# A change to a kernel

A Trainium2 kernel in raw Bass. Each change is traced through the code before it is run; then its result is given, and at the end why.

## The inputs

From the reference program:

~~~python
D_MODEL = 1024
BATCH = 1
SEQ = 256
DEPTH = 2
CHUNK = 64
N_MIXERS = 2
N_A_LAYERS = (DEPTH + 1) // 2
N_B_LAYERS = DEPTH // 2
EPS = 1e-6
RET_HEADS = 4
RET_QK_DIM = D_MODEL // RET_HEADS
RET_V_DIM = 2 * RET_QK_DIM
RET_V_WIDTH = RET_HEADS * RET_V_DIM
RET_IN_WIDTH = 2 * D_MODEL + 2 * RET_V_WIDTH
ROPE_BASE = 10000.0
SGU_BLOCK = 128
SGU_GROUPS = 8
SGU_FFN = 6 * D_MODEL
SGU_HALF = SGU_FFN // 2
SGU_GROUP_DIM = SGU_HALF // SGU_GROUPS
PEER_HEADS = 8
PEER_NKEYS = 128
PEER_EXPERTS = PEER_NKEYS * PEER_NKEYS
PEER_KEY_DIM = 256
PEER_HALF = PEER_KEY_DIM // 2
PEER_TOPK = 16
PEER_TOKEN_BLOCK = 128
DEPTH_2 = 1
MEM_LEN = 256
ATT_WIDTH = D_MODEL // 2
HEAD_DIM = 64
N_ATT_HEADS = ATT_WIDTH // HEAD_DIM
CONV_WIDTH = D_MODEL - ATT_WIDTH
CONV_K = 3
DILATED_PATTERNS = ((128, 1), (512, 4), (2048, 16))
N_MEM_HEADS = 4
MEM_HEAD_DIM = D_MODEL // N_MEM_HEADS
D_FF = 4 * D_MODEL
NORM_EPS = 1e-6
NEG_INF = -1e30
IN_COLS = 3 * ATT_WIDTH + 3 * CONV_WIDTH
def setup_inputs(seed=0):
    out = dict(first_inputs(seed))
    for name, value in second_inputs(seed + 1).items():
        if name != "x":
            out[name + "_2"] = value
    return out
def setup_inputs(seed=0):
    import zlib
    import numpy as np
    out = dict(_drawn_inputs(seed))
    spreads = {}
    factors = {'sgu_b_in': 4.619,
     'sgu_ln_g': 4.043,
     'sgu_ln_b': 7.774,
     'g_mix_2': 3.757,
     'g_attn_out_2': 8.0,
     'g_conv_out_2': 8.0,
     'g_xattn_2': 8.0,
     'g_mem_2': 8.0,
     'g_mlp_2': 4.993,
     'g_final_2': 2.736}
    for name, (base, spread) in spreads.items():
        noise = np.random.default_rng([zlib.crc32(name.encode()), seed]).standard_normal(out[name].shape)
        drawn = base * np.exp(spread * noise) if base else spread * noise
        out[name] = __import__('jax').numpy.asarray(drawn.astype(out[name].dtype))
    for name, factor in factors.items():
        out[name] = (out[name] * factor).astype(out[name].dtype)
    return out
~~~

## The kernel

This version passes the check below. Parts that the changes do not touch are left out, as marked.

~~~python
import collections
from contextlib import ExitStack
import numpy as np
import concourse.bass as bass
from concourse import mybir
F32 = mybir.dt.float32
F32R = mybir.dt.float32r
BF16 = mybir.dt.bfloat16
I32 = mybir.dt.int32
U32 = mybir.dt.uint32
ALU = mybir.AluOpType
ACT = mybir.ActivationFunctionType
AX_X = mybir.AxisListType.X
P = 128
D = 1024
S = 256
TT = S // P
KD = D // P
# ... lines 19 to 21 left out
RET_QK = D // RET_HEADS
# ... lines 23 to 83 left out
    at, before, held = [], [], {}
# ... lines 85 to 96 left out
MODS = [(0, 1), (0, 0), (1, 0), (1, 1), (0, 2), (0, 3), (0, 4), (0, 5), (1, 2), (1, 3), (1, 4), (1, 5)]
MOD = {name: v for v, name in enumerate(MODS)}
STAGED = (6 * [[("arena", 20480), ("arena", 21504), ("mod", 4), ("mod", 5)]])[2:] + 2 * [[("arena", 20480), ("arena", 21504), ("arena", 17920), ("arena", 18944)]] \
    + 2 * [[("arena", 24576), ("mod", 4), ("mod", 5)]] + [[("arena", 24576), ("mod", 5)], [("arena", 21504), ("arena", 22528), ("arena", 23552)]]
SUMMED = [0, 1, 2, 3, 4, 5, 3, 3, 4, 5]
def ada_places():
    place, before, held = [], [], {}
    for v, allowed in enumerate(STAGED):
        free = sorted(allowed, key=lambda a: held.get(a, -1))
        for k in range(KD):
            place.append(free[k % len(free)])
            before.append(held.get(place[-1]))
            held[place[-1]] = v * KD + k
    return place, before
RET_ADAS = [(0, 0)] + 3 * [(1, 1)] + 6 * [(2, 2)] + [(2, 2), (2, 1)]
# ... lines 112 to 117 stand in the diff
    out = [("ret_in", c) for c in range(11)] + [("ret_y", 0), ("ret_y", 1), ("ret_in", 11), ("ret_y", 2), ("ret_y", 3)] + [("ret_out", c) for c in range(2)]
    out += [("query", 0, c) for c in range(4)] + [("peer", 0, t) for t in range(TT)]
    out += [("sgu_v", c) for c in range(6)] + [("sgu_u", c) for c in range(6)] + [("sgu_out", c) for c in range(2)]
# ... lines 121 to 126 left out
def small_in_order():
    def turned(n):
        return [("hT", n, t, g) for t, g in (sorted(ALL, key=lambda p: p[1]) if n in BY_HALVES else ALL)]
    def mods(*vs):
        return [("mod", v, half) for v in vs for half in range(2)]
# ... lines 132 to 149 left out
def two_blocks(nc, w, out):
    MATS = matrices(w)
    blocks, first_block_of = [], {}
    for name, ap, kt, ns in MATS:
        inner = len(ns) if name == ("w_out",) else 1
        for n in ns:
            first_block_of[name + (n,)] = len(blocks) + (n if inner > 1 else ns.index(n) * (kt // BK))
        places = [(n, kb) for n in ns for kb in k_order(name, kt)]
        for n, kb in sorted(places, key=lambda place: place[1]) if inner > 1 else places:
            blocks.append(ap[n, kb].rearrange("p (k n) -> p k n", k=BK))
    SUM = sums_in_order()
    SMALL = small_in_order()
# ... lines 162 to 192 left out
    with ExitStack() as ctx:
        def sb(name, shape, dt=F32):
            return ctx.enter_context(nc.sbuf_tensor(name, shape, dt))
        def sem(name):
            return ctx.enter_context(nc.semaphore(name))
        mod_base = (nc.sbuf_base + 31) // 32 * 32
        mod = sb("mod", [P, 2, 3, D])
        ring_base = (nc.sbuf_base + 31) // 32 * 32
        ring = sb("ring", [P, R, BK, BN])
        arena_base = (nc.sbuf_base + 31) // 32 * 32
        ARENA = 25600
        arena = sb("arena", [P, ARENA])
# ... lines 205 to 216 stand in the diff
        ms = sb("ms", [P, TT])
        eps = sb("eps", [P, 2])
        root = sb("root", [P, TT])
        rstd = sb("rstd", [P, TT])
        hp = [sb("head_even", [P, 8]), sb("head_odd", [P, 8])]
        hs = hp[0]
        col = sb("col", [P, 89])
        first_cols = sb("first_cols", [P, 2, KD])
        def at(name, offset, *shape, dt=F32):
            assert offset + int(np.prod(shape)) <= ARENA, name
            return nc.alloc_sbuf_tensor_at(name, [P, *shape], dt, offset=arena_base + 4 * offset)[:]
        hT_high, hT_low = at("hT_high", 0, KD, S, dt=F32R), at("hT_low", 2048, KD, S, dt=F32R)
# ... lines 229 to 234 stand in the diff
        r_ygT = (at("r_yg_high", 4096, 16, S, dt=F32R), at("r_yg_low", 8192, 16, S, dt=F32R))
        r_v, r_h, r_g = at("r_v", 8192, TT, 2048), at("r_h", 4096, TT, D), at("r_g", 12288, TT, 2048)
# ... lines 237 to 240 left out
        early_raw = [at("early_scores", 6144, BK, BN), nc.alloc_sbuf_tensor_at("early_mod", [P, BK, BN], F32, offset=mod_base + 12288)[:]]
        early_low = [at("early_scores_low", 6144, BK, BN, dt=F32R), nc.alloc_sbuf_tensor_at("early_mod_low", [P, BK, BN], F32R, offset=mod_base + 12288)[:]]
# ... lines 243 to 246 left out
        high_rows = [nc.alloc_sbuf_tensor_at(f"uv_high{i}", [P, 2, D], F32, offset=high_base + 8192 * (2 + i))[:] for i in range(2)]
        uv_rows = arena_rows + high_rows + [spare[:]]
        p_h = nc.alloc_sbuf_tensor_at("p_h", [P, TT, D], F32, offset=gain_base)[:]
# ... lines 250 to 265 left out
        s_stats = nc.alloc_sbuf_tensor_at("s_stats", [P, TT, 6, 6], F32, offset=junk_base)[:]
        s_mean = nc.alloc_sbuf_tensor_at("s_mean", [P, TT, 2], F32, offset=junk_base + 4 * 72)[:]
        m_h = nc.alloc_sbuf_tensor_at("m_h", [P, TT, D], F32, offset=mod_base)[:]
        m_kT = nc.alloc_sbuf_tensor_at("m_kT", [P, KD, S], F32, offset=mod_base + 8192)[:]
        m_v = nc.alloc_sbuf_tensor_at("m_v", [P, TT, D], F32, offset=mod_base)[:]
        m_row_gain = nc.alloc_sbuf_tensor_at("m_row_gain", [P, D], F32, offset=mod_base + 8192)[:]
# ... lines 272 to 284 left out
        part, ss_last = ms, hp[1][:, 0:TT]
        final_gain, mix_gain, x_gain, f_gain, out_gain = gain[:, 0, :], mod[:, 1, 1, :], gain[:, 1, :], gain[:, 0, :], gain[:, 1, :]
# ... lines 287 to 294 left out
        small_ready = sem("small_ready")
# ... lines 296 to 302 left out
        c_ready, ones_ready = sem("c_ready"), sem("ones_ready")
        x_ready, root_ready, h_ready = sem("x_ready"), sem("root_ready"), sem("h_ready")
        first_in = [sem(f"first_in{k}") for k in range(KD)]
# ... lines 306 to 311 stand in the diff
        scores_ready = sem("scores_ready")
        y_sq, y_ms, y_root, yg_ready = sem("y_sq"), sem("y_ms"), sem("y_root"), sem("yg_ready")
        keys_in = sem("keys_in")
# ... lines 315 to 336 left out
            def did(ins, signal=step, value=None):
                if signal is step:
                    count[0] += 1
                    value = count[0]
                ins.then_inc(signal, 1)
                pending[signal.name] = (signal, value)
# ... lines 343 to 357 left out
        def taken_small(name):
            i = SMALL[name]
# ... lines 360 to 362 left out
        def small_of(name):
            return small[SMALL[name] % 2]
# ... lines 365 to 375 left out
        def summed(v):
            return mod[:, SUMMED[v - 2] // 3, SUMMED[v - 2] % 3, :]
# ... lines 378 to 381 left out
        for after, count in zip((25, 25, 26, 27, 28, 29), RET_LATER):
# ... lines 383 to 394 left out
        def load_ada(eng, j):
            (l, part), k, old = MODS[2 + j // KD], j % KD, ADA_BEFORE[j]
            if old is not None:
                eng.wait_ge(ada_used, old + (1 if old % KD == KD - 1 else 2))
# ... lines 399 to 404 left out
            eng.dma_start(ada_rows[ADA_AT[j]], w["ada_w"][l, k * P:(k + 1) * P, part * D:(part + 1) * D]).then_inc(ada_landed[j][0], 16)
        def mod_of(v):
            l, part = MODS[v]
# ... lines 408 to 412 left out
        def half(g):
            return slice(g * 512, (g + 1) * 512)
        def wait_mod(eng, v):
            for half in range(2):
                eng.wait_ge(*taken_small(("mod", v, half)))
# ... lines 418 to 450 left out
        def _(pool):
            def load_gain(dst, row, signal):
                pool.dma_start(dst, bc(row.rearrange("(a d) -> a d", a=1), [P, D])).then_inc(signal, 16)
            def gathers(l):
                for s in range(TT * PICKS):
# ... lines 456 to 459 left out
                    if s == OPEN_AT:
                        pool.wait_ge(small_ready, SMALL[("scores", l, 3, TT - 1)] + 1)
# ... lines 462 to 500 left out
            def load_gain_and_bias(v):
                l, part = MODS[v]
# ... lines 503 to 507 left out
                if v > 2:
                    pool.wait_ge(ada_used, KD * (v - 3) + 1)
                if v == 8:
                    pool.wait_ge(bias_zero, 2)
                pool.dma_start(bias_row[0:1, :], w["ada_b"][l:l + 1, part * D:(part + 1) * D]).then_inc(bias_in, 16)
# ... lines 513 to 539 left out
        def _(pe):
# ... lines 541 to 543 left out
            def open_small(name):
                i = SMALL[name]
                if i >= 2:
                    pe.wait_ge(small_taken[i % 2], i // 2)
            def split(i):
                if i in low_by_pool:
                    pe.wait_ge(w_low_pool, low_by_pool.index(i) + 1)
                else:
                    pe.wait_ge(w_low, low_by_dve.index(i) + 1)
# ... lines 553 to 585 left out
            def columns_product(name, mat, n, rhs, kt=KD, before=None, parts=None, during=None, tiles=range(4)):
# ... lines 587 to 590 left out
                for kb in parts:
# ... lines 592 to 595 left out
                    for nt in tiles:
                        if during and kb == parts[0]:
                            during(nt)
                        for k in range(BK):
                            kk = kb * BK + k
                            n_tile = slice(nt * P, (nt + 1) * P)
# ... lines 602 to 607 left out
            def first_columns_product():
# ... lines 609 to 611 left out
                for kb in range(2):
                    i = first_block_of[name] + kb
                    high, low = ring_high[:, high_at[i]], raw_lows[raw_at[i]]
                    for term, (a, b) in enumerate(((high, hT[0]), (high, hT[1]), (low, hT[0]))):
# ... lines 616 to 619 left out
                        for k in range(BK):
# ... lines 621 to 623 left out
                            for nt in range(4):
                                n_tile = slice(nt * P, (nt + 1) * P)
                                mm = nc.tensor.matmul(acc[:, nt // 2, nt % 2 * S:(nt % 2 + 1) * S], a[:, k, n_tile], b[:, kk, :],
                                                      start=(kk == 0 and nt % 2 == 0 and term == 0), stop=(kk == KD - 1 and term == 2),
# ... lines 628 to 633 stand in the diff
                    name = ("mod", v, half)
                    open_small(name)
                    nc.tensor.matmul(small_of(name)[:, :], ones[:], rows[:, half * 512:(half + 1) * 512],
                                     start=True, stop=True).then_inc(small_ready, 1)
            def sum_first_columns(v):
                pe.wait_ge(first_used, KD + v)
                name = ("first_mod", v)
                open_small(name)
                for f in range(KD):
                    mm = nc.tensor.matmul(small_of(name)[:, f:f + 1], first_rows[KD - 1][:, 1 - v, f * P:(f + 1) * P], ones[:, 0:1],
                                          start=True, stop=True)
                mm.then_inc(small_ready, 1)
            def keep_running(name, count):
                open_small(name)
                for _ in range(count):
                    nc.tensor.matmul(small_of(name)[:, :].rearrange("p (a b) -> p a b", b=P), ident[:],
                                     ones[:].unsqueeze(1).broadcast_to([P, 4, P]), start=True, stop=True)
            def keep_warm(name, count):
                open_sum(name)
                for _ in range(count):
                    nc.tensor.matmul(sum_of(name)[:, 0, :].rearrange("p (a b) -> p a b", b=P), ident[:],
                                     ones[:].unsqueeze(1).broadcast_to([P, 4, P]), start=True, stop=True)
            def turn_group(n, h, t, g):
                pe.wait_ge(h_ready, h_count(n, t, g))
                name = ("hT", n, t, g)
                open_small(name)
                for k in range(4):
                    mm = nc.tensor.transpose(small_of(name)[:, k * P:(k + 1) * P],
                                             h[:, t, (4 * g + k) * P:(4 * g + k + 1) * P], ident[:])
                mm.then_inc(small_ready, 1)
# ... lines 664 to 693 left out
            def retention():
# ... lines 695 to 697 left out
                def attend(h):
# ... lines 699 to 702 left out
                    open_small(name)
                    sc = small_of(name)
                    for jt in range(TT):
                        o = sc[:, 0:S] if jt == 0 else sc[:, S:S + P]
                        for half in range(2):
                            mm = nc.tensor.matmul(o, r_kT[:, 2 * h + half, jt * P:(jt + 1) * P],
                                                  r_qT[:, 2 * h + half, jt * P:S], start=(half == 0), stop=(half == 1))
                    mm.then_inc(small_ready, 1)
# ... lines 711 to 721 left out
                def turn_head(h):
                    pe.wait_ge(yg_ready, h + 1)
                    for b in (2 * h, 2 * h + 1):
                        name = ("ygT", b)
                        open_small(name)
                        for q in range(4):
                            t, f = q % 2, 2 * b + q // 2
                            mm = nc.tensor.transpose(small_of(name)[:, q * P:(q + 1) * P], r_g[:, t, f * P:(f + 1) * P], ident[:])
                        mm.then_inc(small_ready, 1)
# ... lines 731 to 754 left out
            def peer(l):
# ... lines 756 to 797 left out
                def scores(c):
                    pe.wait_ge(keys_in, 16 * (l + 1))
                    pe.wait_ge(*taken_sum(("query", l, c)))
                    for t in range(TT):
# ... lines 802 to 806 left out
                        mm.then_inc(small_ready, 1)
# ... lines 808 to 825 left out
                for t in range(TT):
                    open_small(("scores", l, 0, t))
                    head_scores(small_of(("scores", l, 0, t)), t, (0, 1) if t else (1,)).then_inc(small_ready, 1)
                columns_product(("query", l, 1), ("query", l), 1, hT, parts=(0,), tiles=(1, 2, 3))
                columns_product(("query", l, 1), ("query", l), 1, hT, parts=(1,))
                def between(s):
                    if s in PIECES:
                        piece = PIECES.index(s) + 8
# ... lines 834 to 838 left out
                    if s == TAKE_AT[3] + 4:
                        sum_mod(7 + 4 * l)
                    if l == 0 and s in SUM_AT:
                        if SUM_AT[s] == 3:
                            pe.wait_ge(mod_gain_used, 1)
                        sum_mod(SUM_AT[s])
                    if l == 1 and s in MEM_AT:
                        turn_rows(6, m_h, (MEM_AT.index(s),))
# ... lines 847 to 850 left out
                    if s in TILE_AT:
                        if l == 1:
                            pe.wait_ge(kv_taken, 4)
                        step = TILE_AT.index(s)
# ... lines 855 to 861 left out
                for i in range(UNITS):
# ... lines 863 to 867 left out
                    for k in range(h * TOPK, (h + 1) * TOPK):
# ... lines 869 to 875 left out
                        for half in range(2):
                            mm = nc.tensor.matmul(acc[:, half, :], p_diag[:, n % DIAGS, :], v[:, half * 512:(half + 1) * 512],
                                                  start=(k == 0), stop=(k == PICKS - 1))
                            if s == TT * PICKS - 1 and half == 0:
# ... lines 880 to 884 left out
            def memory_block(c, kb):
# ... lines 886 to 892 left out
                for k in range(BK):
                    kk = kb * BK + k
                    if c < 2:
                        for nt in range(4):
                            n_tile = slice(nt * P, (nt + 1) * P)
# ... lines 898 to 908 left out
            def sgu():
                turn_rows(2, p_h, (1,))
# ... lines 911 to 917 stand in the diff
                    for q in range(2):
                        f = 2 * b + q
                        for t in range(TT):
                            mm = nc.tensor.matmul(small_of(name)[:, q * S + t * P:q * S + (t + 1) * P],
                                                  s_v[:, t, f * P:(f + 1) * P], s_wsT[:, f // (CU // GROUPS), :],
                                                  start=True, stop=True)
                    mm.then_inc(small_ready, 1)
                def mix_next(kb):
                    for b in (2 * kb + 2, 2 * kb + 3):
                        if b < CU // 2:
# ... lines 928 to 936 stand in the diff
                        mix(1)
                    columns_product(("sgu_u", c), ("sgu_u",), c, hT)
                rows_product(("sgu_out", 0), ("sgu_out",), 0, s_us, CU, mix_next)
                rows_product(("sgu_out", 1), ("sgu_out",), 1, s_us, CU, lambda kb: sum_mod(10) if kb == 2 else None, apart=2)
            def softmax_turned(tag, h, blocks_of):
                name = (tag + "T", h)
                open_small(name)
                for q, src in enumerate(blocks_of):
                    mm = nc.tensor.transpose(small_of(name)[:, q * P:(q + 1) * P], src, ident[:])
                mm.then_inc(small_ready, 1)
            def hybrid():
# ... lines 948 to 963 left out
                def att_out(b):
# ... lines 965 to 967 left out
                    open_small(name)
                    for j in range(2):
                        h, pT = 2 * b + j, b_pT[b % 2][:, j, :]
                        o = [small_of(name)[:, (2 * t + j) * HD:(2 * t + j + 1) * HD] for t in range(TT)]
# ... lines 972 to 975 left out
                    mm.then_inc(small_ready, 1)
# ... lines 977 to 1000 left out
                for t in range(TT):
                    pe.wait_ge(arow_ready, t + 1)
                    name = ("att_rows", t)
                    open_small(name)
                    for q in range(4):
                        mm = nc.tensor.transpose(small_of(name)[:, q * P:(q + 1) * P], b_att[:, t, q * P:(q + 1) * P], ident[:])
                    mm.then_inc(small_ready, 1)
# ... lines 1008 to 1011 left out
                for c in range(2):
                    open_sum(("w_out", c))
                    for t in range(TT):
                        if c == 0 and t == 1:
                            pe.wait_ge(sq_ready, 1)
                            open_small(("conv_sq",))
                            for q in range(4):
                                mm = nc.tensor.matmul(small_of(("conv_sq",))[:, 0:S], ones[:], b_sq[:, q, :], start=(q == 0), stop=(q == 3))
                            mm.then_inc(small_ready, 1)
# ... lines 1021 to 1030 left out
            def memory():
# ... lines 1032 to 1043 left out
                def attend(h):
                    pe.wait_ge(*taken_small(("mattT", h)))
                    name = ("matto", h)
                    open_small(name)
                    for e in range(2):
                        for m in range(2):
                            mm = nc.tensor.matmul(small_of(name)[:, e * S:(e + 1) * S],
                                                  m_v[:, m, h * S + e * P:h * S + (e + 1) * P], n_pT[:, h % 2, m, :],
                                                  start=(m == 0), stop=(m == 1))
                    mm.then_inc(small_ready, 1)
# ... lines 1054 to 1081 left out
                rows_product(("o_mem", 1), ("o_mem",), 1, n_oT, KD, first_half)
            def mlp():
                for c in range(8):
# ... lines 1085 to 1091 stand in the diff
            sum_first_columns(0)
            sum_first_columns(1)
            retention()
# ... lines 1095 to 1101 left out
        def _(dve):
# ... lines 1103 to 1106 left out
            def lows(upto):
                while split_blocks[0] <= upto:
                    i = split_blocks[0]
                    if i not in low_by_pool:
                        dve.wait_ge(w_high, i + 1)
                        did(V.tensor_tensor(raw_lows[raw_at[i]], raws[raw_at[i]], ring_high[:, high_at[i]].bitcast(F32), ALU.subtract),
                            w_low, low_by_dve.index(i) + 1)
                    split_blocks[0] += 1
            lowered = [0]
            def low_of(dst, high, full, name=None, signal=(dve_step, None)):
                lowered[0] += 1
                dve.wait_ge(t_high, lowered[0])
                did(V.tensor_tensor(dst, full, high.bitcast(F32), ALU.subtract), *(taken_small(name) if name else signal))
            def lows_hT(n, groups=ALL):
                for t, g in groups:
                    name = ("hT", n, t, g)
                    place = (slice(None), slice(4 * g, 4 * g + 4), slice(t * P, (t + 1) * P))
                    low_of(hT_low[place], hT_high[place], small_of(name)[:, :].rearrange("p (k t) -> p k t", t=P), name)
            ada_done, scaled = [0], [0]
# ... lines 1126 to 1131 stand in the diff
                        dve.wait_ge(bias_in, 16 * (v - 1))
                    if j:
                        dve.wait_ge(ada_used, j)
                    if k == KD - 1 and v > 7:
                        dve.wait_ge(small_ready, SMALL[("mod", v - 1, 1)] + 1)
                    did(V.scalar_tensor_tensor(out=summed(v) if k == KD - 1 else rows, in0=rows, scalar=col[:, k:k + 1], in1=ada_rows[ADA_AT[j - 1]] if k else bias_row,
                                               op0=ALU.mult, op1=ALU.add), ada_used, j + 1)
# ... lines 1139 to 1150 left out
            def scale_row(v):
                scaled[0] += 1
                dve.wait_ge(mod_gain_in, 16 * scaled[0])
                for half in range(2):
                    name, part = ("mod", v, half), slice(half * 512, (half + 1) * 512)
                    dve.wait_ge(small_ready, SMALL[name] + 1)
                    did(V.scalar_tensor_tensor(out=mod_of(v)[:, part], in0=small_of(name)[:, :], scalar=1.0, in1=mod_gain[:, part],
# ... lines 1158 to 1160 left out
            def norm(n, src, dst, scale, shift=None, shift_mod=None, begun=False):
# ... lines 1162 to 1176 left out
                for t, g in ALL:
                    if n == 6:
                        ins = V.scalar_tensor_tensor(out=dst[:, t, half(g)], in0=src[:, t, half(g)], scalar=rstd[:, t:t + 1], in1=scale[:, half(g)],
                                                     op0=ALU.mult, op1=ALU.mult)
                    else:
                        ins = V.scalar_tensor_tensor(out=dst[:, t, half(g)], in0=dst[:, t, half(g)], scalar=rstd[:, t:t + 1], in1=shift[:, half(g)],
                                                     op0=ALU.mult, op1=ALU.add)
                    did(ins, h_ready, h_count(n, t, g))
            def finish_tile(n, t, h, shift):
# ... lines 1186 to 1188 left out
                for g in range(2):
                    did(V.scalar_tensor_tensor(out=h[:, t, half(g)], in0=h[:, t, half(g)], scalar=rstd[:, t:t + 1], in1=shift[:, half(g)],
# ... lines 1191 to 1214 left out
            def product_by_halves(n, name, g, scale):
                dve.wait_ge(sum_ready, SUM[name] + 1)
                for t in range(TT):
                    xc = x[:, t, half(g)]
# ... lines 1219 to 1222 left out
                    did(V.tensor_tensor(b_h[:, t, half(g)], xc, scale[:, half(g)], ALU.mult), h_ready, h_count(n, t, g))
# ... lines 1224 to 1238 left out
            def first_modulations():
# ... lines 1240 to 1261 left out
                for v in range(2):
                    name = ("first_mod", v)
                    dve.wait_ge(small_ready, SMALL[name] + 1)
# ... lines 1265 to 1315 left out
            def retention():
                def decayed(h):
                    name = ("ret_s", h)
                    dve.wait_ge(small_ready, SMALL[name] + 1)
# ... lines 1320 to 1598 left out
            def sgu():
# ... lines 1600 to 1617 left out
                def mixed(b):
                    name = ("mixed", b)
                    dve.wait_ge(small_ready, SMALL[name] + 1)
# ... lines 1621 to 1678 left out
            def hybrid():
                def att_max(b):
                    name, stat = ("att", b), b_stat[:, b % 2]
                    dve.wait_ge(sum_ready, SUM[name] + 1)
                    for t in range(TT):
                        part, keys = slice(t * P, t * P + (t + 1) * P), (t + 1) * P
# ... lines 1685 to 1696 left out
                def att_take(b):
                    name, split_heads = ("atto", b), dict(t=TT, j=2)
                    dve.wait_ge(small_ready, SMALL[name] + 1)
# ... lines 1700 to 1751 left out
                dve.wait_ge(small_ready, SMALL[name] + 1)
# ... lines 1753 to 1771 left out
            def memory():
# ... lines 1773 to 1796 left out
                for h in range(0, MEM_HEADS, 2):
# ... lines 1798 to 1805 left out
                    for g in (h, h + 1):
                        name = ("matto", g)
                        low_of(n_oT[1][:, 2 * g:2 * g + 2, :].rearrange("p e t -> p (e t)"),
                               n_oT[0][:, 2 * g:2 * g + 2, :].rearrange("p e t -> p (e t)"), small_of(name)[:, :], name)
# ... lines 1810 to 1817 left out
            def mlp():
# ... lines 1819 to 1831 left out
                def add_scaled(c, t):
                    name, xc = ("down", c), x[:, t, half(c)]
# ... lines 1834 to 1843 left out
                for t in range(TT):
                    one = slice(t, t + 1)
# ... lines 1846 to 1850 left out
                    dve.wait_ge(root_ready, norm_count(9, t))
                    did(V.reciprocal(ss[:, one], root[:, one]))
                    settle()
                    did(V.tensor_scalar(f_out[:, t, :], f_out[:, t, :], ss[:, one], None, ALU.mult))
                    settle()
                    dve.sem_inc(out_ready, 1)
            did(V.memset(ones[:], 1.0), ones_ready, 1)
            did(V.memset(eps[:], EPS), ones_ready, 2)
            did(V.memset(bias_row, 0.0), bias_zero, 1)
            first_modulations()
            retention()
            peer(0)
# ... lines 1863 to 1868 left out
        def _(act):
# ... lines 1870 to 1872 left out
            def highs(upto):
                while split_blocks[0] <= upto:
# ... lines 1875 to 1878 left out
                    did(A.activation(ring_high[:, high_at[i]], raws[raw_at[i]], ACT.Copy), w_high, i + 1)
                    split_blocks[0] += 1
            raised = [0]
            def high_of(dst, full):
                raised[0] += 1
                did(A.activation(dst, full, ACT.Copy), t_high, raised[0])
# ... lines 1885 to 1897 left out
            def first_half_root(n):
# ... lines 1899 to 1902 left out
                did(A.activation(part[:], ss[:], ACT.Identity, scale=1.0 / D, bias=eps[:, 0:1]))
                settle()
            def last_half_root(n, t):
                one = slice(t, t + 1)
                act.wait_ge(x_ready, norm_count(n, t))
                square(x[:, t, 512:D], ss_last[:, one])
                did(A.activation(root[:, one], ss_last[:, one], ACT.Sqrt, scale=1.0 / D, bias=part[:, one]), root_ready, norm_count(n, t))
            def tile_root(n, t):
                one = slice(t, t + 1)
# ... lines 1912 to 1915 left out
            def last_tile_root(l):
                n, one = (5 if l else 2), slice(1, 2)
# ... lines 1918 to 1920 left out
                did(A.activation(part[:, one], ss[:, one], ACT.Identity, scale=1.0 / D, bias=eps[:, 0:1]))
# ... lines 1922 to 1924 left out
            def final_tile_square(t):
                one = slice(t, t + 1)
                act.wait_ge(final_rows, t + 1)
                did(A.activation(junk[:], b_h[:, t, :], ACT.Square, accum_out=ss_last[:, one]), final_sq, t + 1)
            def final_tile_root(t):
                one = slice(t, t + 1)
# ... lines 1931 to 1933 left out
            def take_hT(n, groups=ALL):
                for t, g in groups:
                    name = ("hT", n, t, g)
                    act.wait_ge(small_ready, SMALL[name] + 1)
                    high_of(hT_high[:, 4 * g:4 * g + 4, t * P:(t + 1) * P],
                            small_of(name)[:, :].rearrange("p (k t) -> p k t", t=P))
            def take_first_tile(n):
                for g in range(2):
                    name = ("hT", n, 0, g)
                    take_small(name, p_hT[:, 4 * g:4 * g + 4, :], small_of(name)[:, :].rearrange("p (k t) -> p k t", t=P))
            def take_small(name, dst, src):
                act.wait_ge(small_ready, SMALL[name] + 1)
                did(A.activation(dst, src, ACT.Copy), *taken_small(name))
            def take_sum(name, dst, func=ACT.Copy):
                act.wait_ge(sum_ready, SUM[name] + 1)
# ... lines 1949 to 1954 stand in the diff
                    take_small(name, mod_of(v)[:, half * 512:(half + 1) * 512], small_of(name)[:, :])
            def retention():
# ... lines 1957 to 1966 left out
                def yg_high(h):
                    for b in (2 * h, 2 * h + 1):
                        act.wait_ge(small_ready, SMALL[("ygT", b)] + 1)
                        high_of(r_ygT[0][:, 2 * b:2 * b + 2, :].rearrange("p f t -> p (f t)"), small_of(("ygT", b))[:, :])
# ... lines 1971 to 1984 left out
                for c in range(4):
                    if c == 3:
                        root_table()
                        head_root(0)
                        head_root(1)
# ... lines 1990 to 1996 stand in the diff
                head_root(3)
                yg_high(1)
                highs(first + 2)
# ... lines 2000 to 2005 stand in the diff
                first_half_root(1)
                load_keys(0)
# ... lines 2008 to 2013 left out
            def peer(l):
# ... lines 2015 to 2020 left out
                def take_scores(c):
                    for t in range(TT):
                        name = ("scores", l, c, t)
                        heads = slice(0 if c or t else S, 512)
                        take_small(name, p_s[:, c, t, heads], small_of(name)[:, heads])
                first = query_first[l]
                act.wait_ge(head_ready, l + 1)
                did(A.activation(p_qT[:, 0, 0:2, 0:P], sum_of(("query", l, 1))[:, 0, 0:S].rearrange("p (a t) -> p a t", t=P), ACT.Copy), head_taken, l + 1)
# ... lines 2029 to 2031 left out
                did(A.activation(p_s[:, 0, 0, 0:S], sum_of(("query", l, 1))[:, 1, 0:S], ACT.Copy), first_copied, l + 1)
                highs(first + 3)
                act.wait_ge(query_head, l + 1)
                did(A.activation(p_qT[:, 0, 0:2, :].rearrange("p a t -> p (a t)"), sum_of(("query", l, 0))[:, 0, :], ACT.Copy))
                act.wait_ge(sum_ready, SUM[("query", l, 0)] + 1)
                did(A.activation(p_qT[:, 0, 2:4, :].rearrange("p a t -> p (a t)"), sum_of(("query", l, 0))[:, 1, :], ACT.Copy),
# ... lines 2038 to 2042 left out
                for i in range(UNITS):
                    if l == 1 and i - KV_UNIT in (2, 4, 6, 8):
# ... lines 2045 to 2047 left out
                        did(A.activation(dst, pair[kv_pair][:, :, :], ACT.Copy), kv_taken, c + 1)
                    for k in range(TOPK):
# ... lines 2050 to 2057 left out
                        did(A.activation(p_w[:, d:d + 1], p_act[:, d:d + 1], ACT.Copy, scale=p_gate[:, s % PICKS:s % PICKS + 1]))
# ... lines 2059 to 2061 left out
                        did(A.activation(p_diag[:, n % DIAGS, :], ident[:], ACT.Copy, scale=p_w[:, d:d + 1]), diag_ready, n + 1)
# ... lines 2063 to 2073 left out
                        if s == TAKE_AT[3] + 6:
                            take_mod(7 + 4 * l)
                        if l == 0 and s - 2 in SUM_AT:
                            take_mod(SUM_AT[s - 2])
                        if l == 1 and k == 10 and KV_UNIT <= i < KV_UNIT + 8:
                            highs(kv_first + i - KV_UNIT + 2)
                        if l == 1 and s - 2 in MEM_AT:
                            t = MEM_AT.index(s - 2)
# ... lines 2082 to 2092 left out
                    final_tile_square(1)
                    final_tile_root(1)
                take_hT(2 if l == 0 else 5, ((1, 0), (1, 1)))
# ... lines 2096 to 2117 stand in the diff
                    for q in range(4):
                        f = 4 * c + q
                        did(A.activation(s_u[:, f, :], sum_of(name)[:, q // 2, q % 2 * S:(q % 2 + 1) * S], ACT.Gelu_apprx_tanh,
# ... lines 2121 to 2139 left out
            def hybrid():
# ... lines 2141 to 2148 left out
                def take_turned(b):
                    for j in range(2):
                        name = ("attT", 2 * b + j)
                        take_small(name, b_pT[b % 2][:, j, :], small_of(name)[:, 0:384])
# ... lines 2153 to 2170 left out
                for tap, dst in ((1, b_sq), (2, b_tap)):
                    for q in range(4):
                        did(A.activation(dst[:, q, :], b_uT[:, q, tap:tap + S], ACT.Copy,
# ... lines 2174 to 2184 left out
                for t in range(TT):
                    act.wait_ge(small_ready, SMALL[("att_rows", t)] + 1)
                    high_of(b_mT[0][:, 0:4, t * P:(t + 1) * P], small_of(("att_rows", t))[:, :].rearrange("p (k t) -> p k t", t=P))
# ... lines 2188 to 2194 left out
            def memory():
# ... lines 2196 to 2205 left out
                def turned_and_out(h):
                    for g in (h, h + 1):
                        take_small(("mattT", g), n_pT[:, g % 2, :, :].rearrange("p m t -> p (m t)"), small_of(("mattT", g))[:, :])
                    for g in (h, h + 1):
                        act.wait_ge(small_ready, SMALL[("matto", g)] + 1)
                        high_of(n_oT[0][:, 2 * g:2 * g + 2, :].rearrange("p e t -> p (e t)"), small_of(("matto", g))[:, :])
# ... lines 2212 to 2244 left out
                highs(block_after(("down",), 1))
                for t in range(TT):
                    last_half_root(9, t)
# ... lines 2248 to 2253 stand in the diff
                square(x[:, t, :], ss[:, t:t + 1])
            did(A.activation(root[:], ss[:], ACT.Sqrt, scale=1.0 / D, bias=eps[:, 0:1]), root_ready, 1)
            settle()
# ... lines 2257 to 2259 left out
            for t, g in ALL:
                did(A.activation(r_h[:, t, half(g)], x[:, t, half(g)], ACT.Copy, scale=rstd[:, t:t + 1]), h_ready, h_count(0, t, g))
            for t, g in ALL:
                name = ("hT", 0, t, g)
                take_small(name, r_xT[:, 4 * g:4 * g + 4, t * P:(t + 1) * P], small_of(name)[:, :].rearrange("p (k t) -> p k t", t=P))
# ... lines 2265 to 2279 left out
def shape_constants():
# ... lines 2281 to 2294 left out
    half = RET_QK // 2
    inv_freq = (1.0 / (f(ROPE_BASE) ** (np.arange(half, dtype=f) / f(half)))).astype(f)
# ... lines 2297 to 2331 left out
~~~

## The check

Each version is built for the chip and then run in the instruction-level simulator with its race detector on. The run must end, and the outputs must be finite and agree with the reference within bounds. A version can fail by a data race, a semaphore race, a deadlock, NaN or inf, wrong values, a read of memory that it has not written, or a refusal by the build. The simulator fills memory that was never written with NaN and refuses most reads of bytes that still belong to an earlier tile. The race detector takes semaphore waits and drains, with what follows from them, as order. Queue order serves between TensorE's matmuls and transposes, except in the row-tile case below; on another engine it does not order a compute instruction's write after an earlier compute instruction's read, whatever the distance. It also counts as data races, when nothing orders them, two engines on one PSUM bank and 32-partition quadrant, reads included; two matmuls from different row tiles of one tiling mode into one bank and quadrant; and two Pool instructions in which different Q7 cores both read or both write the same 16 partitions, the cores being counted from each operand's start partition. A wait on an engine's compute instruction covers its earlier compute instructions. Most reads of SBUF or PSUM bytes last written under another tensor's name are refused, padding included.

## Change 1, to the kernel above

~~~diff
--- before.py
+++ after.py
@@ -112,6 +112,8 @@
 RET_LATER = (1, 1, 2, 2, 2, 3)
 SUM_AT = {66: 2, 74: 3}
 FILL = {2: 4, 5: 7}
+SPLIT_SUMS = (4, 5, 6, 8, 9)
+LOW_LATER = 3
 def numbered(names):
     return {name: i for i, name in enumerate(names)}
 def sums_in_order():
@@ -205,12 +207,15 @@
         ring_low = nc.alloc_sbuf_tensor_at("ring_low", [P, R, BK, BN], F32R, offset=ring_base)
         high_base = (nc.sbuf_base + 31) // 32 * 32
         ring_high = sb("ring_high", [P, RH, BK, BN], F32R)
+        spare_base = (nc.sbuf_base + 31) // 32 * 32
         spare = sb("spare", [P, 2, D])
         x = sb("x", [P, TT, D])
         gain_base = (nc.sbuf_base + 31) // 32 * 32
         gain = sb("gain", [P, 2, D])
         ident = sb("ident", [P, P])
+        ones_base = (nc.sbuf_base + 31) // 32 * 32
         ones = sb("ones", [P, P])
+        ones_round = nc.alloc_sbuf_tensor_at("ones_round", [P, P], F32R, offset=ones_base)
         junk_base = (nc.sbuf_base + 31) // 32 * 32
         junk = sb("junk", [P, D], BF16)
         ss = sb("ss", [P, TT])
@@ -229,6 +234,8 @@
         hT = (hT_high, hT_low)
         first_rows = [at(f"first{k}", (8192 + 2048 * k) if k < 7 else 2048, 2, D) for k in range(KD)]
         ada_rows = {a: mod[:, a[1] // 3, a[1] % 3, :] if a[0] == "mod" else at(f"ada{a[1]}", a[1], D) for a in sorted(set(ADA_AT))}
+        mod_low = nc.alloc_sbuf_tensor_at("mod_low", [P, 2, 3, D], F32R, offset=mod_base)
+        row_high = nc.alloc_sbuf_tensor_at("row_high", [P, 2, D], F32R, offset=spare_base)
         mod_gain, bias_row = gain[:, 0, :], gain[:, 1, :]
         r_xT, r_full = at("r_xT", 6144, KD, S), at("r_full", 4096, KD, S)
         r_qT, r_kT = at("r_qT", 4096, KD, S), at("r_kT", 6144, KD, S)
@@ -306,6 +313,7 @@
         first_used, rstd_ready, first_cols_ready, first_low = sem("first_used"), sem("rstd_ready"), sem("first_cols_ready"), sem("first_low")
         ada_in = {a: sem(f"ada_in_{a[0]}{a[1]}") for a in ada_rows}
         ada_used, bias_zero = sem("ada_used"), sem("bias_zero")
+        row_high_ready, row_low_ready, ones_rounded = sem("row_high_ready"), sem("row_low_ready"), sem("ones_rounded")
         mod_gain_in, mod_gain_used = sem("mod_gain_in"), sem("mod_gain_used")
         kv_ready, kv_taken, mem_gain_in = sem("kv_ready"), sem("kv_taken"), sem("mem_gain_in")
         rope_ang, rope_raw, rope_ready = sem("rope_ang"), sem("rope_raw"), sem("rope_ready")
@@ -628,6 +636,18 @@
                                                       skip_group_check=True)
                     mm.then_inc(sum_ready if kb else w_used, 1)
             def sum_mod(v):
+                if v in SPLIT_SUMS:
+                    n = SPLIT_SUMS.index(v)
+                    place = SUMMED[v - 2]
+                    pe.wait_ge(row_high_ready, n + 1)
+                    pe.wait_ge(row_low_ready, n + 1)
+                    for half in range(2):
+                        name, part = ("mod", v, half), slice(half * 512, (half + 1) * 512)
+                        open_small(name)
+                        nc.tensor.matmul(small_of(name)[:, :], ones_round[:], row_high[:, n % 2, part], start=True, stop=False)
+                        nc.tensor.matmul(small_of(name)[:, :], ones_round[:], mod_low[:, place // 3, place % 3, part],
+                                         start=False, stop=True).then_inc(small_ready, 1)
+                    return
                 pe.wait_ge(ada_used, (v - 1) * KD)
                 rows = summed(v)
                 for half in range(2):
@@ -911,7 +931,6 @@
                 second_tile(2, ("sgu_v", 0), ("sgu_v",), 6)
                 for c in range(1, 6):
                     rows_product(("sgu_v", c), ("sgu_v",), 6 + c, hT, KD)
-                sum_mod(8)
                 def mix(b):
                     name = ("mixed", b)
                     open_small(name)
@@ -928,9 +947,10 @@
                             mix(b)
                     pe.wait_ge(us_done, 2 * kb + 2)
                 for c in range(6):
-                    if c == 3:
+                    if c == 1:
+                        sum_mod(8)
+                    if c == 5:
                         sum_mod(9)
-                    if c == 5:
                         pe.wait_ge(v_ready, TT)
                         pe.wait_ge(ws_zero, 1)
                         mix(0)
@@ -1085,7 +1105,7 @@
                     columns_product(("up", c), ("up",), c, hT, before=parts_of_hT(8), during=None if c else turn_late(8, b_h))
                 for c in range(2):
                     rows_product(("down", c), ("down",), c, f_a, 32, lambda kb: pe.wait_ge(a_low, kb + 1), apart=2 * c)
-            pe.wait_ge(ones_ready, 2)
+            pe.wait_ge(ones_rounded, 1)
             pe.wait_ge(cst_in, 16)
             turn_rows(0, r_h)
             keep_running(("first_mod", 0), 4)
@@ -1126,6 +1146,11 @@
             def adas(count):
                 for j in range(ada_done[0], ada_done[0] + count):
                     v, k = 2 + j // KD, j % KD
+                    if k == LOW_LATER and v - 1 in SPLIT_SUMS:
+                        n, place = SPLIT_SUMS.index(v - 1), SUMMED[v - 3]
+                        dve.wait_ge(row_high_ready, n + 1)
+                        did(V.tensor_tensor(mod_low[:, place // 3, place % 3, :], mod[:, place // 3, place % 3, :], row_high[:, n % 2, :].bitcast(F32), ALU.subtract),
+                            row_low_ready, n + 1)
                     rows = ada_rows[ADA_AT[j]]
                     dve.wait_ge(*ada_landed[j])
                     if k == 0:
@@ -1949,6 +1974,12 @@
                 did(A.activation(dst, sum_of(name)[:, :, :], func), *taken_sum(name))
             def columns(t):
                 return t.rearrange("p (a b) t -> p a (b t)", b=2)
+            def row_split(v):
+                n, place = SPLIT_SUMS.index(v), SUMMED[v - 2]
+                if n >= 2:
+                    act.wait_ge(small_ready, SMALL[("mod", SPLIT_SUMS[n - 2], 1)] + 1)
+                act.wait_ge(ada_used, (v - 1) * KD)
+                did(A.activation(row_high[:, n % 2, :], mod[:, place // 3, place % 3, :], ACT.Copy), row_high_ready, n + 1)
             def take_mod(v):
                 for half in range(2):
                     name = ("mod", v, half)
@@ -1990,7 +2021,11 @@
                         take_mod(4)
                         highs(first)
                         yg_high(0)
+                    if c == 1:
+                        row_split(4)
                     highs(block_after(("ret_in",), 8 + c))
+                    if c == 2:
+                        row_split(5)
                     take_sum(("ret_in", 8 + c), r_g[:, :, c * 512:(c + 1) * 512], ACT.Silu)
                 root_table()
                 head_root(2)
@@ -2000,6 +2035,7 @@
                 yg_high(2)
                 highs(first + 3)
                 yg_high(3)
+                row_split(6)
                 highs(first + 4)
                 take_mod(5)
                 highs(query_first[0] + 1)
@@ -2096,22 +2132,26 @@
                 act.wait_ge(uv_used, TT * PICKS * (l + 1))
             def sgu():
                 for c in range(6):
+                    if c == 5:
+                        row_split(8)
                     highs(block_after(("sgu_v",), 6 + c))
                     act.wait_ge(v_raw, c + 1)
                     vc = s_v[:, :, c * BN:(c + 1) * BN]
                     did(A.activation(vc, vc, ACT.Gelu_apprx_tanh), v_gelu, c + 1)
-                take_mod(8)
                 def us_high(b):
                     act.wait_ge(us_ready, b + 1)
                     high_of(s_us[0][:, 2 * b:2 * b + 2, :], s_t[:, 4 + 2 * (b % 2):6 + 2 * (b % 2), :])
                 for c in range(6):
                     name = ("sgu_u", c)
                     if c == 5:
+                        take_mod(9)
                         for b in range(2):
                             us_high(b)
                     highs(block_after(("sgu_u",), c) - (c == 5))
-                    if c == 3:
-                        take_mod(9)
+                    if c == 1:
+                        take_mod(8)
+                    if c == 2:
+                        row_split(9)
                     act.wait_ge(sum_ready, SUM[name] + 1)
                     if c == 3:
                         act.wait_ge(v_gained, TT)
@@ -2248,6 +2288,7 @@
             act.wait_ge(c_in, 16)
             act.wait_ge(ones_ready, 2)
             did(A.activation(col[:, 0:KD], col[:, 0:KD], ACT.Silu), c_ready, 1)
+            did(A.activation(ones_round[:], ones[:], ACT.Copy), ones_rounded, 1)
             root_table()
             act.wait_ge(x_in, 16)
             for t in range(TT):
~~~

### Trace

1. Hunks in order.
   - Constants: `SPLIT_SUMS`, `LOW_LATER`.
   - Memory: `spare_base` is noted. `ones_round` [P,128] F32R is placed at `ones_base`. `mod_low` F32R is placed over `mod`, and `row_high` [P,2,D] F32R over `spare`.
   - Semaphores: three added.
   - PE `sum_mod`: two F32R matmuls per half for v in 4, 5, 6, 8, 9.
   - PE `sgu`: `sum_mod(8)` moves to c==1 and `sum_mod(9)` to c==5.
   - PE start: it waits on `ones_rounded` in place of `ones_ready`.
   - DVE `adas`: a subtraction into `mod_low` at k==3 of the following v.
   - ACT: `row_split` is defined and called for 4, 5, 6, 8, 9, and `take_mod(8)` and `take_mod(9)` move.
   - ACT start: a Copy writes `ones_round` from `ones`.

2. Space. `ones_base`, `spare_base` and `mod_base` are each `sbuf_base` rounded up to 32 just before the matching `sb`. The aliases take no bytes. `ones` is 512 bytes per partition, `spare` 8192 and `mod` 24576; the aliases have equal sizes. Three semaphores are added to a total that cannot be formed from the printed lines.

3. Operand rules. The split matmul has `ones_round` (F32R, K=128, M=128) and `row_high[:, n % 2, part]` (F32R, N=512). The output is 512 fp32, one bank. Both operands are rounded by an ACT or DVE write with F32R output. The first has start=True and the second start=False, stop=True, into the same bytes. Legal, and the group clears its bits first.

4. Indices by hand. `SUMMED[v-2]` gives 4→place 2, 5→3, 6→4, 8→3, 9→3. `row_high` slots for n=0..4 are 0, 1, 0, 1, 0.
   In `adas`, v=5, k=3 gives v-1=4, n=0 and `SUMMED[v - 3]`=SUMMED[2]=2, which agrees. v=10 gives v-1=9, n=4 and SUMMED[7]=3, which agrees.

5. Can a slot be overwritten while PE or DVE still reads it? Slot 0 is rewritten for v=6 (n=2) after `small_ready` passes `("mod", 4, 1)`. That matmul follows PE's wait on `row_low_ready` >= 1, which covers DVE's read of `row_high`. v=8 waits on 5 and v=9 on 6. Closed.

6. Place 3 serves both v=8 and v=9. The final accumulation for v=9 (k=7, v>7) waits for `SMALL[("mod", 8, 1)] + 1`, so PE has read `mod_low` for 8. ACT's read for 8 is ordered by `row_high_ready`, which DVE waits on before the in-place subtraction. The write for v=9 under `mod` comes later and is what ACT reads. Closed.

7. Could the new waits form a cycle? ACT `row_split(4)` sits at c==1 of the last four `ret_in` chunks and needs `ada_used` 24. DVE's low for 4 is at v=5, k=3, that is j=27, after 24 accumulations. `ada_used` 24 is signalled by j=23, before that DVE wait, so this pair makes no cycle.
   `row_split(6)` waits for the small sum of 4, and DVE's low for 6 falls at v=7, k=3. The calls of `adas(count)` and the place of `sum_mod(6)` are left out.
   In `sgu`, `row_split(8)` precedes the last `v_gelu`. PE reaches `sum_mod(8)` after `("sgu_u", 0)`, and ACT takes it at c==1. `row_split(9)` at c==2 precedes PE's `sum_mod(9)` at c==5, and ACT's `take_mod(9)` comes at c==5, before `us_high`. The relative small order 8, 9, mixed is unchanged. No cycle is visible.

8. `spare` is the last entry of `uv_rows`. `row_high` for 6 must be consumed before the gathers of `peer(0)` write it, and for 8 it must come after the last reads of those gathers. `act.wait_ge(uv_used, TT * PICKS * (l + 1))` stands at the end of ACT's peer, before `sgu`, which closes the second. For the first, the gather lines and the call for 6 are left out, so it stays open.

9. The bytes of `ones`: who wrote them last, under which name? DVE writes `V.memset(ones[:], 1.0)` as `ones`. ACT waits `ones_ready` 2 and runs `A.activation(ones_round[:], ones[:], ACT.Copy)`, which covers the same 128 columns on all partitions under the name `ones_round`. It signals `ones_rounded`. PE opens with `pe.wait_ge(ones_rounded, 1)`, so all PE reads follow this write. The value stays 1.0 and no race exists.

10. Which PE reads still say `ones`? `keep_running(("first_mod", 0), 4)` reads `ones[:].unsqueeze(1).broadcast_to([P, 4, P])`. `sum_first_columns` reads `ones[:, 0:1]`. The unsplit `sum_mod` reads `ones[:]`, for v=2, 3, 7, 10, 11. The `conv_sq` product reads it too.
   Does any line rewrite `ones` as `ones` after the Copy? The memset is earlier, being what ACT waited for, and no printed line writes it again. The check refuses most reads of bytes last written under another tensor's name, and every one of these reads is such a read. Elsewhere rounded bytes are read under the name that wrote them: `ring_high[...]​.bitcast(F32)`, `high.bitcast(F32)`, and `row_high[:, n % 2, :].bitcast(F32)` in the new line. The reads of `ones` got no such treatment.

11. The same question for `mod` and `spare`. After DVE writes `mod_low`, the PE reads it as `mod_low`, and later sums write `mod` again before reading. `row_high` is read only as `row_high`, and gathers rewrite `spare` before its use. These hold on the printed lines.

12. Weighing. The arithmetic, slot rotation and semaphore order of the split hold where printed. The read of `ones` after the in-place Copy to `ones_round` is certain on every schedule, because PE waits for that Copy, and it is met at the start in `keep_running`, before any split sum. The forecast is a refused read of bytes that belong to another tensor's name. The remaining doubt is mostly whether the refusal reaches two whole-tensor aliases of equal shape.

Verdict before the run: it reads memory that it has not written, or goes out of bounds (chance of passing: 24 in 100).

### Result

The version read memory that it had not written, or went out of bounds.

~~~text
RuntimeError: Attempt to read data for sbuf tensor ones (id: 15) accessed memory that's potentially conflicting with
  - ones_round_50 (line 218, 
~~~

## Trying a fix

Step 10 found it. The refused read names `ones` (id: 15); the conflicting `ones_round_50` carries line 218, its allocation, where the message is cut. A repair must give every PE reader, left-out ones likely included, the name the Copy wrote; rebinding `ones` does so without space.

~~~diff
--- before.py
+++ after.py
@@ -215,6 +215,7 @@
         ident = sb("ident", [P, P])
         ones_base = (nc.sbuf_base + 31) // 32 * 32
-        ones = sb("ones", [P, P])
+        ones_raw = sb("ones", [P, P])
         ones_round = nc.alloc_sbuf_tensor_at("ones_round", [P, P], F32R, offset=ones_base)
+        ones = ones_round[:].bitcast(F32)
         junk_base = (nc.sbuf_base + 31) // 32 * 32
         junk = sb("junk", [P, D], BF16)
@@ -1880,5 +1881,5 @@
                     settle()
                     dve.sem_inc(out_ready, 1)
-            did(V.memset(ones[:], 1.0), ones_ready, 1)
+            did(V.memset(ones_raw[:], 1.0), ones_ready, 1)
             did(V.memset(eps[:], EPS), ones_ready, 2)
             did(V.memset(bias_row, 0.0), bias_zero, 1)
@@ -2289,5 +2290,5 @@
             act.wait_ge(ones_ready, 2)
             did(A.activation(col[:, 0:KD], col[:, 0:KD], ACT.Silu), c_ready, 1)
-            did(A.activation(ones_round[:], ones[:], ACT.Copy), ones_rounded, 1)
+            did(A.activation(ones_round[:], ones_raw[:], ACT.Copy), ones_rounded, 1)
             root_table()
             act.wait_ge(x_in, 16)
~~~

The memset and the Copy's source keep the name `ones`; every later reader sees an F32 view of `ones_round`, and PE already waits for `ones_rounded`. No byte or semaphore is added. A left-out reader that waits only for `ones_ready` would now fail. The first error came at the start, so the order of the `adas` calls, `mod_low` over `mod` and `row_high` over `spare` remain unproved. These hidden faults weigh more than the patch itself. Chance of passing: 70 in 100.

The patched version passed the check.

The run confirms that the rest of the change passes with it, though not on a chip. The patch only quiets the check: the Copy still writes 1.0 over the same bytes, and PE reads them after the same wait. It gives up no overlap. "A repair must give every PE reader" the Copy's name is too strong: separate bytes for `ones_round`, 512 per partition, would leave `ones` valid if they fit.

## Why change 1 failed

The deciding rule is the check's: most reads of bytes last written under another tensor's name are refused, even where the value is right and the order sound. Before the change these bytes had the one name `ones`, for DVE's memset and for PE's reads alike, so nothing could be refused.

Only the checker objects to this read: the code leaves 1.0 in those bytes either way, and PE waits for the Copy before reading.

The trace in hindsight. The forecast was right, by the right cause; steps 9 and 10 decided it, and both hold. Recounts agree: slots 0, 1, 0, 1, 0; places 2, 3, 4, 3, 3; `ada_used` 24 against j=27; `ones` 512 bytes, `spare` 8192, `mod` 24576. The result settles the doubt of step 12: an alias of equal shape is refused too. The failing run says nothing of steps 7 and 8, whose `adas` calls, `sum_mod(6)` call and gather lines are left out. The patched version keeps those parts and passes, so in the simulator neither the waits nor the reuse of `spare` fails.

To carry over. When a change adds a second named tensor over live bytes and writes through it, list every later read that still uses the first name with no write under that name in between; under this check most such reads are refused, even when the values are equal and the order is sound. Most reads through the second name of bytes last written under the first are refused in the same way.
